# A change to a kernel

A Trainium2 kernel in raw Bass. Each change is traced through the code before it is run; then its result is given, and at the end why.

## The inputs

From the reference program:

~~~python
D_MODEL = 1024
BATCH = 1
SEQ = 1024
DEPTH = 2
DEC_BATCH = 1
DEC_SEQ = 32
PAST_LEN = 256
CHUNK = 64
A_CHUNK = 128
D_A = D_MODEL // 2
A_HEADS = 4
A_HEAD_DIM = D_A // A_HEADS
D_B = D_MODEL // 2
B_HEADS = 8
B_HEAD_DIM = D_B // B_HEADS
B_CONV = 4
LRU_C = 8.0
D_C = D_MODEL
C_CONV = 3
D_FF = 4 * D_MODEL
N_EVEN = (DEPTH + 1) // 2
N_ODD = DEPTH // 2
D_IN_EVEN = 2 * D_A + 2 * D_B
EPS = 1e-6
kernel_name = "hybrid_gmlp_rglru_shortconv_stream_step"
_drawn_inputs = setup_inputs
def setup_inputs(seed: int = 0) -> dict:
    key = jax.random.key(seed)
    ks = jax.random.split(key, 32)
    nrm = lambda k, shape, s: jax.random.normal(k, shape, jnp.float32) * s
    gain = lambda k, shape: 1.0 + 0.05 * jax.random.normal(k, shape, jnp.float32)
    a_init = jax.random.uniform(ks[19], (N_EVEN, D_B), jnp.float32, 0.9, 0.999)
    return {
        'x_prompt': nrm(ks[0], (BATCH, SEQ, D_MODEL), 1.0),
        'x_sample': nrm(ks[1], (DEC_BATCH, DEC_SEQ, D_MODEL), 1.0),
        'cache_b_conv': nrm(ks[2], (N_EVEN, DEC_BATCH, B_CONV - 1, D_B), 1.0),
        'state_b_h': nrm(ks[3], (N_EVEN, DEC_BATCH, D_B), 0.5),
        'cache_c_conv': nrm(ks[4], (N_ODD, DEC_BATCH, C_CONV - 1, D_C), 1.0),
        'norm_mix_pre': gain(ks[5], (DEPTH, D_MODEL)),
        'norm_mix_post': gain(ks[6], (DEPTH, D_MODEL)),
        'norm_ffn_pre': gain(ks[7], (DEPTH, D_MODEL)),
        'norm_ffn_post': gain(ks[8], (DEPTH, D_MODEL)),
        'w_in_even': nrm(ks[9], (N_EVEN, D_MODEL, D_IN_EVEN), D_MODEL ** -0.5),
        'a_v_gain': gain(ks[10], (N_EVEN, D_A)),
        'a_w_s': nrm(ks[11], (N_EVEN, A_HEADS, A_CHUNK, A_CHUNK), A_CHUNK ** -0.5),
        'a_b_s': 1.0 + 0.1 * jax.random.normal(ks[12], (N_EVEN, A_HEADS, A_CHUNK), jnp.float32),
        'b_conv_w': nrm(ks[13], (N_EVEN, B_CONV, D_B), B_CONV ** -0.5),
        'b_conv_b': nrm(ks[14], (N_EVEN, D_B), 0.01),
        'b_wa': nrm(ks[15], (N_EVEN, B_HEADS, B_HEAD_DIM, B_HEAD_DIM), B_HEAD_DIM ** -0.5),
        'b_ba': nrm(ks[16], (N_EVEN, D_B), 0.1),
        'b_wx': nrm(ks[17], (N_EVEN, B_HEADS, B_HEAD_DIM, B_HEAD_DIM), B_HEAD_DIM ** -0.5),
        'b_bx': nrm(ks[18], (N_EVEN, D_B), 0.1),
        'b_lambda': jnp.log(a_init) - jnp.log1p(-a_init),
        'w_out_even': nrm(ks[20], (N_EVEN, D_A + D_B, D_MODEL), (D_A + D_B) ** -0.5),
        'c_w_in': nrm(ks[21], (N_ODD, D_MODEL, 3 * D_C), D_MODEL ** -0.5),
        'c_conv_w': nrm(ks[22], (N_ODD, C_CONV, D_C), C_CONV ** -0.5),
        'c_w_out': nrm(ks[23], (N_ODD, D_C, D_MODEL), D_C ** -0.5),
        'mlp_up': nrm(ks[24], (DEPTH, D_MODEL, D_FF), D_MODEL ** -0.5),
        'mlp_down': nrm(ks[25], (DEPTH, D_FF, D_MODEL), D_FF ** -0.5),
    }
def setup_inputs(seed=0):
    import zlib
    import numpy as np
    out = dict(_drawn_inputs(seed))
    spreads = {}
    factors = {}
    for name, (base, spread) in spreads.items():
        noise = np.random.default_rng([zlib.crc32(name.encode()), seed]).standard_normal(out[name].shape)
        drawn = base * np.exp(spread * noise) if base else spread * noise
        out[name] = __import__('jax').numpy.asarray(drawn.astype(out[name].dtype))
    for name, factor in factors.items():
        out[name] = (out[name] * factor).astype(out[name].dtype)
    return out
~~~

## The kernel

This version passes the check below. Parts that the changes do not touch are left out, as marked.

~~~python
from contextlib import ExitStack
import concourse.bass as bass
from concourse import mybir
P = 128
D = 1024
SEQ = 1024
DEC = 32
TOK = SEQ + DEC
NT = 3
TT = TOK // NT
KC = D // P
FF = 4096
GROUPS = FF // D
HALF = D // 2
HC = HALF // P
# ... lines 16 to 35 left out
LB = (CB - 1) + SEQ + (CB - 1) + DEC
# ... lines 37 to 39 left out
PB = (CC - 1) + SEQ + (CC - 1) + DEC
# ... lines 41 to 52 left out
def build(nc, A, O):
    with ExitStack() as ctx:
# ... lines 55 to 79 left out
        sq_sum = place("sq_sum", [P, TOK], F32)
# ... lines 81 to 84 left out
        eps = place("eps", [P, 1], F32)
# ... lines 86 to 95 left out
        v_sq = place("v_sq", [P, 9], F32)
        v_root = place("v_root", [P, 9], F32)
        v_rstd = place("v_rstd", [P, 9], F32)
        x_rows = place("x_rows", [P, SEQ // P, D], F32, at_h_hi)
        x_rows_s = place("x_rows_s", [DEC, D], F32, at_h_lo)
# ... lines 101 to 105 left out
        v_tok = place("v_tok", [P, SEQ // P, HALF], F32, at_h_lo)
# ... lines 107 to 115 left out
        v_tok_s = place("v_tok_s", [DEC, HALF], F32, o + HALF * 4)
        ws_t = place("ws_t", [P, HC, P], F32, o + 2 * HALF * 4)
        v_gain_bc = place("v_gain_bc", [P, HALF], F32, o + 3 * HALF * 4)
        assert o + 4 * HALF * 4 <= at_f + CH * 4
# ... lines 120 to 124 left out
        y_rows_s = place("y_rows_s", [DEC, D], F32, at_h_lo)
# ... lines 126 to 131 left out
        w_gained = sem("w_gained")
# ... lines 133 to 159 left out
        rs_ready = sem("rs_ready")
# ... lines 161 to 182 left out
        ws_ok = sem("ws_ok")
        ws_masked = sem("ws_masked")
        vt_pe = sem("vt_pe")
        vt_ok = sem("vt_ok")
        v_ss = sem("v_ss")
        v_rt = sem("v_rt")
# ... lines 189 to 204 left out
        G_MIX_PRE, G_FFN_PRE, G_MIX_POST, G_FFN_POST = 0, 2, 4, 6
# ... lines 206 to 227 left out
        def slots(eng, base, first, n, split_next, work, next_gained):
            inner, after = next_gained
            def gain_of(c):
                return None if inner is None else inner + c
            with eng.Fori(first // 2, n // 2 - 1) as i:
                for s in range(2):
                    c = 2 * i + s
                    split_next(base + c + 1, 1 - s, base // 2 + i + s + 1, gain_of(c + 1))
                    work(base + c, s, c)
            for c in (n - 2, n - 1):
                s = c % 2
                split_next(base + c + 1, 1 - s, (base + c + 1) // 2 + 1, gain_of(c + 1) if s == 0 else after)
# ... lines 240 to 242 left out
        def _(sp):
# ... lines 244 to 265 left out
            sp.dma_start(v_gain_bc[:, :], A["a_v_gain"].to_broadcast([P, HALF])).then_inc(s_in, 16)
# ... lines 267 to 270 left out
            sp.dma_start(O["v"][0, 0], v_tok_s[:, :]).then_inc(out_dma, 16)
# ... lines 272 to 282 left out
                for q in range(6):
                    part = (1, 2, 0)[q % 3]
                    panel_at(ODD_IN + 6 * i + q, q % 2, rows(A["c_w_in"][0], 0, part * KC + 2 * i + q // 3))
            pairs(ODD_OUT, 8, A["c_w_out"][0], 0)
            mlp_loads(1)
            sp.wait_ge(t_ok, 1)
            r = 0
            for name, n, chunks in (("bconv_p", CB - 1, HC), ("bconv_s", CB - 1, HC), ("bh_p", 1, HC), ("bh_s", 1, HC),
                                    ("cconv_p", CC - 1, KC), ("cconv_s", CC - 1, KC)):
                dst = O[name][0] if n == 1 else O[name][0, 0]
                sp.dma_start(dst.rearrange("r (c p) -> (r c) p", p=P), tail_rows[r:r + n * chunks, :]
                             ).then_inc(out_dma, 16)
                r += n * chunks
            yp = O["y_prompt"][0].rearrange("(n p) d -> p n d", p=P)
            for n in range(SEQ // P):
                sp.wait_ge(y_a, n + 1)
                sp.wait_ge(y_b, n + 1)
                sp.dma_start(yp[:, n, :], y_rows[:, n, :]).then_inc(out_dma, 16)
            sp.wait_ge(y_a, 9)
            sp.wait_ge(y_b, 9)
            sp.dma_start(O["y_sample"][0], y_rows_s[:, :]).then_inc(out_dma, 16)
            sp.wait_ge(out_dma, 16 * (1 + 6 + SEQ // P + 1))
        @block.gpsimd
        def _(pool):
            nc.gpsimd.memset(ones[:, :], 1.0).then_inc(consts, 1)
            nc.gpsimd.memset(ident[:, :], 0.0).then_inc(consts, 1)
            nc.gpsimd.memset(eps[:, :], EPS).then_inc(consts, 1)
            pool.wait_ge(consts, 3)
            nc.gpsimd.affine_select(out=ident[:, :], in_=ident[:, :], compare_op=ALU.not_equal, fill=1.0, base=0,
                                    pattern=[[-1, P]], channel_multiplier=1).then_inc(consts, 1)
            def gain(s, load, g):
                pool.wait_ge(w_in[s], 16 * load)
                raw = w_raw[s][:, :].rearrange("p (k n) -> p k n", k=KC)
                vector = vecs[:, V_GAIN + g * KC:V_GAIN + (g + 1) * KC]
                nc.gpsimd.tensor_tensor(raw, raw, vector.unsqueeze(2).to_broadcast([P, KC, P]),
                                        ALU.mult).then_inc(w_gained, 1)
            def gain_of(p, g):
                gain(p % 2, p // 2 + 1, g)
            def join_x(b, last):
                pool.wait_ge(pe_tile, done(last, 2))
                for k in range(KC):
                    c = slice(k * TOK, (k + 1) * TOK)
                    nc.gpsimd.tensor_tensor(x_sum[:, c], x_hi[:, c].bitcast(F32), x_lo[:, c].bitcast(F32),
                                            ALU.add).then_inc(xs, 1)
            def add_f(b, t):
                for k in range(KC):
                    pool.wait_ge(upd_a, 24 * b + 8 * t + k + 1)
                    pool.wait_ge(xs, 8 * b + k + 1)
                    nc.gpsimd.tensor_tensor(pt(x_sum, k, t), pt(x_sum, k, t), pt(f, k, t), ALU.add).then_inc(upd_x, 1)
            def sum_squares(u):
                dst = sq_sum[:, TT:2 * TT]
                for k in range(1, KC):
                    pool.wait_ge(upd_act, 2 * (24 * u + 8 + k + 1))
                    wait(pool, acc_pool, 7 * u + k - 1)
                    a = pt(f, 0, 1) if k == 1 else dst
                    nc.gpsimd.tensor_tensor(dst, a, pt(f, k, 1), ALU.add).then_inc(acc_pool, 1)
            def update(b, next_panel=None, g=None):
                for t in range(NT):
                    add_f(b, t)
                if b < 3:
                    gain_of(next_panel + 2, g)
                    sum_squares(b + 1)
            pool.wait_ge(x0_a, 3)
            pool.wait_ge(x0_b, 3)
            for k in range(KC):
                nc.gpsimd.tensor_tensor(pt(f, k, 0), pt(x_sum, k, 0), pt(x_sum, k, 0), ALU.mult).then_inc(x0_sq, 1)
            pool.wait_ge(c_ok, 1)
            gain_of(0, G_MIX_PRE)
            gain_of(1, G_MIX_PRE)
            pool.wait_ge(x0_t, 10)
            nc.gpsimd.memset(gate_w[:, :, :, :], 0.0).then_inc(zeros, 1)
# ... lines 354 to 365 stand in the diff
                    j = (p - 3) // 2
                    pool.wait_ge(gate_act, 6 * j + 6)
                    nc.gpsimd.tensor_tensor(ig[:, :], ig[:, :], xc[:, :], ALU.mult).then_inc(lru_pool, 1)
                if p in (4, 6, 8, 10):
                    j = p // 2 - 2
                    pool.wait_ge(lru_act, 3 * j + 3)
                    pool.wait_ge(lru_dve, 4 * j + 3)
                    nc.gpsimd.tensor_tensor(q[:, :], q[:, :], lru_t[:, :], ALU.mult).then_inc(lru_pool, 1)
                    pool.wait_ge(lru_pool, 3 * j + 2)
                    nc.gpsimd.tensor_tensor(q[:, :], q[:, :], ig[:, :], ALU.mult).then_inc(lru_pool, 1)
                if p >= 8:
                    c = p - 8
                    buf, m = (hr, c) if c < 4 else (spatial, c - 4)
                    ch = 4 + c if c < 4 else c - 4
                    for t in range(NT):
                        n = 3 * c + t
                        tile = buf[:, m, t * TT:(t + 1) * TT]
                        pool.wait_ge(gelued, 12 + n + 1)
                        if c < 4 and t == 0:
                            pool.wait_ge(scanned, 2 * c + 2)
                            pool.wait_ge(tails, 2 * HC + 2 * c + 2)
                        if c >= 4 and t == 0:
                            pool.wait_ge(sgu_ok, 3 * (c - 4) + 3)
                        nc.gpsimd.tensor_tensor(tile, tile, gelu[p % 2][:, t * TT:(t + 1) * TT],
                                                ALU.mult).then_inc(mix_mul, 1)
                        pool.wait_ge(mix_mul, n + 1)
                        pool.wait_ge(mix_high, n + 1)
                        nc.gpsimd.tensor_tensor(pt(h_lo, ch, t), tile, pt(h_hi, ch, t).bitcast(F32),
                                                ALU.subtract).then_inc(mix_ready, 1)
            def mlp_gains(l):
                g, base = G_FFN_PRE + l, MLP[l]
                gain_of(base + 3, g)
                with pool.Fori(2, 4) as i:
                    for s in range(2):
                        gain(s, base // 2 + 1 + i, g)
                for group in range(1, GROUPS):
                    with pool.Fori(0, 4) as i:
                        for s in range(2):
                            gain(s, base // 2 + 8 * group + 1 + i, g)
            def end_phase(b, last_read, next_panel=None, g=None):
                join_x(b, last_read)
                if b < 3:
                    gain_of(next_panel, g)
                    gain_of(next_panel + 1, g)
                update(b, next_panel, g)
            end_phase(0, EVEN_OUT - 1, MLP[0], G_FFN_PRE)
            mlp_gains(0)
            end_phase(1, MLP[0] + 55, ODD_IN, G_MIX_PRE + 1)
            pool.wait_ge(acc_pool, 7 * 3)
            pool.wait_ge(acc_dve, 2 * 3)
            for i in range(2):
                nc.gpsimd.memset(cp[i][:, 0:CC - 1], 0.0).then_inc(czeros, 1)
            def odd_panel(p, s, c, q, kind, load):
                if load is not None:
                    gain(1 - s, load, G_MIX_PRE + 1)
                if kind == 1:
                    for t in range(NT):
                        pool.wait_ge(evac, done(p, t))
                        for (o0, n, tok, smp) in tile_pieces(t):
                            dst = (PS + CC - 1) if smp else (CC - 1 + tok)
                            nc.gpsimd.tensor_tensor(cp[q][:, dst:dst + n], tmp[t][:, o0:o0 + n], cg[q][:, tok:tok + n],
                                                    ALU.mult).then_inc(cp_ok, 1)
                if kind == 2:
                    pool.wait_ge(cconv, 3 * c + 3)
                    for t in range(NT):
                        pool.wait_ge(evac, done(p, t))
                        for j, (o0, n, tok, smp) in enumerate(tile_pieces(t)):
                            y = cy[q][:, (PS if smp else tok):(PS if smp else tok) + n]
                            m = 24 + 4 * c + t + j
                            nc.gpsimd.tensor_tensor(y, tmp[t][:, o0:o0 + n], y, ALU.mult).then_inc(mix_mul, 1)
                            pool.wait_ge(mix_mul, m + 1)
# ... lines 437 to 453 left out
        def _(pe):
# ... lines 455 to 479 left out
            def col_sums(n, t):
                wait(pe, rooted, n)
                for j in range(NJ):
                    c0 = t * TT + j * JW
                    last = nc.tensor.matmul(ps[0:JW, M0, j:j + 1], sq_sum[:, c0:c0 + JW], ones[:, 0:1],
                                            start=True, stop=True)
                last.then_inc(col, 1)
            def spread(n, t):
                pe.wait_ge(diag, n + 1)
                wait(pe, rs_ready, n)
# ... lines 490 to 572 left out
            for k in range(KC):
                last = nc.tensor.transpose(ps[:, M0, k * DEC:(k + 1) * DEC], x_rows_s[:, k * P:(k + 1) * P],
                                           ident[0:DEC, 0:DEC])
# ... lines 576 to 583 left out
            def even_after(p):
                if p == 2:
                    pe.wait_ge(s_in, 32)
                    pe.wait_ge(rs_ready, 3)
# ... lines 588 to 590 left out
                if p == 11:
                    pe.wait_ge(v_ok, 9)
                    pe.wait_ge(ws_masked, 1)
                    for h in range(HC):
                        for part in range(3):
# ... lines 596 to 598 left out
                            if part < 2:
                                for q in range(4):
                                    m = 4 * part + q
                                    last = nc.tensor.matmul(ps[:, b, q * P:(q + 1) * P], v_tok[:, m, h * P:(h + 1) * P],
                                                            ws_t[:, h, :], start=True, stop=True)
                            else:
                                last = nc.tensor.matmul(ps[:, b, 0:DEC], v_tok_s[:, h * P:(h + 1) * P],
                                                        ws_t[0:DEC, h, 0:DEC], start=True, stop=True)
                            last.then_inc(sgu_pe, 1)
            def gate(j, n):
                g, t = 1 - n // 3, n % 3
                n += 6 * j
                if n == 6 * j:
# ... lines 612 to 614 left out
                    wait(pe, vt_ok, 3 * (2 * j - 2))
# ... lines 616 to 618 left out
            def values_to_rows(c, half):
                g = gelu[c % 2]
                if half == 0:
                    pe.wait_ge(gate_act, 6 * ((c + 4) // 2))
                    wait(pe, vt_ok, 3 * c)
# ... lines 624 to 629 left out
                else:
                    pe.wait_ge(vt_ok, 3 * c + 1)
                    last = nc.tensor.transpose(ps[0:DEC, M0, 0:P], g[:, SEQ:TOK], ident[:, :])
# ... lines 633 to 676 left out
            for n in range(9):
                w = P if n < 8 else DEC
# ... lines 679 to 688 left out
        def _(act):
# ... lines 690 to 702 left out
            def high(p, s, load, gained):
                if gained is None:
                    act.wait_ge(w_in[s], 16 * load)
                else:
                    act.wait_ge(w_gained, gained + 1)
# ... lines 708 to 711 left out
            def rs_root(n):
                act.wait_ge(col, n + 1)
                wait(act, inverted, n)
                nc.scalar.activation(root[0:JW, :], ps[0:JW, M0, 0:NJ], ACT.Sqrt, bias=eps[0:JW, 0:1],
                                     scale=1.0 / D).then_inc(rooted, 1)
            def rs_copy(n, t):
                act.wait_ge(bc, n + 1)
                nc.scalar.copy(rstd[:, t * TT:(t + 1) * TT], ps[:, M1, 0:TT]).then_inc(rs_ready, 1)
            def split_x(u, t, k0=0, k1=KC):
                for k in range(k0, k1):
# ... lines 722 to 724 left out
                    nc.scalar.activation(pt(f, k, t), pt(x_sum, k, t), ACT.Square).then_inc(upd_act, 1)
            def square_out(n, p, m, t):
                act.wait_ge(evac, done(p, t))
                wait(act, f_acc, n - 1 if isinstance(p, int) and p - p % 2 in PAIRED else n - 2)
                nc.scalar.activation(tmp[t][:, :], pt(f, m, t), ACT.Square).then_inc(f_sq, 1)
# ... lines 730 to 768 left out
                rs_copy(post_n(b, 2), 2)
                if b < 3:
                    split_x(b + 1, 1, 6, 8)
                    split_x(b + 1, 2)
            def relu_split(n, p, c, t):
                act.wait_ge(evac, done(p, t))
                nc.scalar.activation(tmp[t][:, :], tmp[t][:, :], ACT.Square).then_inc(h_sq, 1)
                act.wait_ge(h_sq, n + 1)
                nc.scalar.copy(pt(h_hi, c, t), tmp[t][:, :]).then_inc(h_high, 1)
            def mlp(l, u, next_panel=None):
                for g in range(GROUPS):
                    base = MLP[l] + 16 * g
                    n0 = 96 * l + 24 * g
                    def work(p, s, c, n0=n0):
                        for t in range(NT):
                            relu_split(n0 + 3 * c + t, p, c, t)
                    if g == 0:
                        high_of(base + 2, True)
                        for t in range(NT):
                            rs_root(pre_n(u, t))
                            rs_copy(pre_n(u, t), t)
                            for s in range(2):
                                relu_split(n0 + 2 * t + s, base + s, s, t)
                    up = gained_index(base)
                    slots(act, base, 2 if g == 0 else 0, 8, high, work, (up, None))
                    d = base + 8
                    if g < GROUPS - 1:
                        slots(act, d, 0, 8, high, lambda p, s, c: None, (None, up + 8))
                out_squares(2 * l + 1, MLP[l] + 56)
                end_phase(2 * l + 1, next_panel)
            act.wait_ge(consts, 4)
            xk = x_sum[:, :].rearrange("p (k n) -> p k n", k=KC)
            for n in range(SEQ // P):
                act.wait_ge(x0_t, n + 1)
                nc.scalar.copy(xk[:, 4:8, n * P:(n + 1) * P],
                               ps[:, 2 * (n % 3) + 1, :].rearrange("p (k n) -> p k n", k=4)).then_inc(x0_b, 1)
                if n == 2:
                    act.wait_ge(x0_a, 3)
                    act.wait_ge(x0_b, 3)
                    for k in range(KC):
                        nc.scalar.copy(pt(x_hi, k, 0), pt(x_sum, k, 0)).then_inc(upd_act, 2)
                if n == 5:
                    act.wait_ge(c_t, 1)
                    nc.scalar.copy(vecs[:, :], ps[:, M1, 0:V_ROWS]).then_inc(c_ok, 1)
                    act.wait_ge(x0_a, 6)
                    act.wait_ge(x0_b, 6)
                    split_x(0, 1, 0, 4)
            act.wait_ge(c_t, 2)
            nc.scalar.copy(caches[:, :], ps[:, M1, 0:CACHE_ROWS]).then_inc(c_ok, 1)
            high_of(0, True)
            split_x(0, 1, 4, 8)
            high_of(1, True)
            act.wait_ge(x0_a, 9)
            act.wait_ge(x0_b, 8)
            split_x(0, 2)
            act.wait_ge(c_ok, 1)
            nc.scalar.activation(soft[:, 0, :], vecs[:, V_LAMBDA:V_LAMBDA + HC], ACT.Abs).then_inc(soft_act, 1)
            act.wait_ge(soft_act, 1)
            nc.scalar.activation(soft[:, 1, :], soft[:, 0, :], ACT.Exp, scale=-1.0).then_inc(soft_act, 1)
            def conv_rows(j):
                act.wait_ge(evac, done(j, 2))
                act.wait_ge(pad_in, 1)
                nc.scalar.copy(tail_b[:, 0, :, j], xb_pad[:, j, SEQ:SEQ + CB - 1]).then_inc(tails, 1)
                nc.scalar.copy(tail_b[:, 1, :, j], xb_pad[:, j, LB - (CB - 1):LB]).then_inc(tails, 1)
            xc, q, ig, rc = lru
            act.wait_ge(zeros, 2)
            act.wait_ge(c_ok, 2)
            nc.scalar.copy(xb_pad[:, :, LS:LS + CB - 1], cache_b.rearrange("p r c -> p c r")).then_inc(pad_in, 1)
            high_of(2, True)
            for t in range(NT):
                rs_root(pre_n(0, t))
# ... lines 840 to 845 stand in the diff
                    act.wait_ge(ws_pe, 1)
                    nc.scalar.copy(ws_t[:, :, :].rearrange("p h j -> p (h j)"), ps[:, M1, :]).then_inc(ws_ok, 1)
                if p in (2, 3):
                    conv_rows(p)
                if p in (3, 5, 7, 9):
                    j = (p - 3) // 2
                    act.wait_ge(gate_act, 6 * j + 6)
                    if j == 0:
                        act.wait_ge(soft_ok, SOFT_STEPS)
                    nc.scalar.activation(rc[:, :], q[:, :], ACT.Exp, scale=soft[:, 8, j:j + 1]).then_inc(lru_act, 1)
                    act.wait_ge(lru_act, 3 * j + 1)
                    nc.scalar.activation(q[:, :], q[:, :], ACT.Tanh, scale=soft[:, 7, j:j + 1]).then_inc(lru_act, 1)
                if 5 <= p < 9:
                    c = p - 5
                    for half in range(2):
                        act.wait_ge(vt_pe, 3 * c + half + 1)
                        nc.scalar.copy(v_tok[:, 4 * half:4 * half + 4, c * P:(c + 1) * P],
                                       ps[:, M0 + half, :].rearrange("p (n j) -> p n j", n=4)).then_inc(vt_ok, 1)
                if p in (3, 5, 7, 9):
                    j = (p - 3) // 2
                    act.wait_ge(lru_act, 3 * j + 2)
                    act.wait_ge(lru_dve, 4 * j + 2)
                    nc.scalar.activation(q[:, :], q[:, :], ACT.Sqrt, scale=4.0).then_inc(lru_act, 1)
                if 5 <= p < 9:
                    c = p - 5
                    act.wait_ge(vt_pe, 3 * c + 3)
                    nc.scalar.copy(v_tok_s[:, c * P:(c + 1) * P], ps[0:DEC, M0, 0:P]).then_inc(vt_ok, 1)
                if p in (5, 7, 9, 11):
                    j = (p - 5) // 2
                    act.wait_ge(scanned, 2 * j + 2)
                    nc.scalar.copy(tail[:, T_H + j:T_H + j + 1], hr[:, j, SEQ - 1:SEQ]).then_inc(tails, 1)
                    nc.scalar.copy(tail[:, T_H + HC + j:T_H + HC + j + 1], hr[:, j, TOK - 1:TOK]).then_inc(tails, 1)
                if p >= 4:
                    for t in range(NT):
                        n = 3 * (p - 4) + t
                        act.wait_ge(evac, done(p, t))
                        if 6 <= p < 10:
                            act.wait_ge(vt_pe, 3 * (p - 5))
                        if p >= 10:
                            act.wait_ge(mix_mul, 3 * (p - 9))
                        nc.scalar.activation(gelu[p % 2][:, t * TT:(t + 1) * TT], tmp[t][:, :],
                                             ACT.Gelu_apprx_tanh).then_inc(gelued, 1)
                        if p >= 8:
                            c = p - 8
                            buf, m = (hr, c) if c < 4 else (spatial, c - 4)
                            ch = 4 + c if c < 4 else c - 4
                            act.wait_ge(mix_mul, 3 * c + t + 1)
                            nc.scalar.copy(pt(h_hi, ch, t), buf[:, m, t * TT:(t + 1) * TT]).then_inc(mix_high, 1)
                if p in (2, 4, 6, 8):
                    j = p // 2 - 1
                    for o in range(2):
                        g = 1 - o
                        for t in range(3):
                            n = 6 * j + 3 * o + t
                            act.wait_ge(gate_pe, n + 1)
                            if t == 0 and j > 0:
                                if o == 0:
                                    act.wait_ge(lru_pool, 3 * j)
                                else:
                                    act.wait_ge(scanned, 2 * j)
# ... lines 906 to 925 stand in the diff
            def odd_pad(c, q):
                act.wait_ge(czeros, 2)
                wait(act, cconv, 3 * c - 3)
                nc.scalar.copy(cp[q][:, PS:PS + CC - 1].unsqueeze(2), cache_c[:, :, ds(c, 1)]).then_inc(cpad_in, 1)
            def odd_tail(c, q):
                act.wait_ge(cp_ok, 4 * c + 4)
                nc.scalar.copy(tail_c[:, 0, :, ds(c, 1)], cp[q][:, SEQ:SEQ + CC - 1].unsqueeze(2)).then_inc(ctails, 1)
                nc.scalar.copy(tail_c[:, 1, :, ds(c, 1)], cp[q][:, PB - (CC - 1):PB].unsqueeze(2)).then_inc(ctails, 1)
            def odd_high(c, q):
                for t in range(NT):
                    for j, (o0, n, tok, smp) in enumerate(tile_pieces(t)):
                        act.wait_ge(mix_mul, 24 + 4 * c + t + j + 1)
                        y = cy[q][:, (PS if smp else tok):(PS if smp else tok) + n]
                        nc.scalar.copy(h_hi[:, ds(c * TOK + tok, n)], y).then_inc(mix_high, 1)
            def odd_panel(i, k, has_high=True, has_gain=True):
                p, c, q = ODD_IN + 6 * i + k, 2 * i + k // 3, k // 3
                if has_high:
                    high(p + 1, 1 - k % 2, ODD_IN // 2 + 3 * i + (k + 1) // 2 + 1, 48 + 6 * i + k + 1 if has_gain else None)
                if k % 3 == 0:
                    odd_pad(c, q)
                if k % 3 == 1:
                    odd_tail(c, q)
                if k % 3 == 2:
                    odd_high(c, q)
            high_of(ODD_IN + 2, True)
            for t in range(NT):
                rs_root(pre_n(2, t))
                rs_copy(pre_n(2, t), t)
            odd_pad(0, 0)
            odd_tail(0, 0)
            for k in range(2, 6):
                odd_panel(0, k)
            with act.Fori(1, KC // 2 - 1) as i:
                for k in range(6):
                    odd_panel(i, k)
            for k in range(6):
                odd_panel(KC // 2 - 1, k, has_gain=k < 5)
            out_squares(2, ODD_OUT)
            end_phase(2, MLP[1])
            mlp(1, 3)
            act.wait_ge(t_pe, 1)
            nc.scalar.copy(tail_rows[:, :], ps[0:T_COLS, M0, 0:P]).then_inc(t_ok, 1)
            for n in range(9):
                w = P if n < 8 else DEC
                dst = y_rows[:, n, 512:D] if n < 8 else y_rows_s[:, 512:D]
                act.wait_ge(y_pe, 2 * n + 2)
                nc.scalar.copy(dst, ps[0:w, 2 * (n % 3) + 1, :]).then_inc(y_b, 1)
        @block.vector
        def _(dve):
            steps = [0]
            def link(ins):
                ins.then_inc(soft_ok, 1)
                steps[0] += 1
                dve.wait_ge(soft_ok, steps[0])
            def softplus():
                dve.wait_ge(soft_act, 2)
                e, z, z2, poly = soft[:, 1, :], soft[:, 2, :], soft[:, 3, :], soft[:, 4, :]
                link(nc.vector.tensor_scalar(soft[:, 0, :], e, 2.0, None, ALU.add))
                link(nc.vector.reciprocal(soft[:, 5, :], soft[:, 0, :]))
                link(nc.vector.tensor_tensor(z, e, soft[:, 5, :], ALU.mult))
                link(nc.vector.tensor_tensor(z2, z, z, ALU.mult))
                link(nc.vector.tensor_scalar(poly, z2, 1.0 / 15, 1.0 / 13, ALU.mult, ALU.add))
                for odd in (11, 9, 7, 5, 3, 1):
                    link(nc.vector.tensor_tensor(poly, poly, z2, ALU.mult))
                    link(nc.vector.tensor_scalar(poly, poly, 1.0 / odd, None, ALU.add))
                link(nc.vector.tensor_tensor(poly, poly, z, ALU.mult))
                link(nc.vector.tensor_scalar(soft[:, 6, :], vecs[:, V_LAMBDA:V_LAMBDA + HC], -1.0, 0.0, ALU.mult,
                                             ALU.max))
                link(nc.vector.scalar_tensor_tensor(soft[:, 6, :], poly, 2.0, soft[:, 6, :], ALU.mult, ALU.add))
                link(nc.vector.tensor_scalar(soft[:, 7, :], soft[:, 6, :], 4.0, None, ALU.mult))
                link(nc.vector.tensor_scalar(soft[:, 8, :], soft[:, 6, :], -8.0, None, ALU.mult))
                assert steps[0] == SOFT_STEPS
# ... lines 998 to 1015 left out
            def sum_squares(u, t):
# ... lines 1017 to 1021 left out
                nc.vector.tensor_reduce(sq_sum[:, t * TT:(t + 1) * TT], squares, mybir.AxisListType.X, ALU.add
# ... lines 1023 to 1029 left out
            def update(b, t, k0=0, k1=KC):
                if k0 == 0:
                    dve.wait_ge(rs_ready, post_n(b, t) + 1)
# ... lines 1033 to 1040 left out
            def add_out(n, p, s, m, t, copy, stat):
# ... lines 1042 to 1047 left out
                if stat:
                    dst = sq_sum[:, t * TT:(t + 1) * TT]
# ... lines 1050 to 1088 left out
            def begin_phase(u, base, evacuate):
                sum_squares(u, 0)
                low_of(base + 2)
                for t in range(NT):
# ... lines 1093 to 1095 left out
                    dve.wait_ge(rs_ready, pre_n(u, t) + 1)
# ... lines 1097 to 1106 left out
            def mlp(l, u, next_panel=None):
                for g in range(GROUPS):
                    base = MLP[l] + 16 * g
                    n0 = 96 * l + 24 * g
                    def up(p, s, c, n0=n0):
                        for t in range(NT):
                            relu(n0 + 3 * c + t, p, s, c, t)
                    def down(p, s, c, g=g):
                        for t in range(NT):
                            add_out(None, p, s, c, t, g == 0, False)
                    if g == 0:
                        begin_phase(u, base, lambda p, s, t, n0=n0: relu(n0 + 2 * t + s, p, s, s, t))
                    slots(dve, base, 2 if g == 0 else 0, 8, low, up, (None, None))
                    if g < GROUPS - 1:
                        slots(dve, base + 8, 0, 8, low, down, (None, None))
                out_chunks(2 * l + 1, MLP[l] + 56, False)
                end_phase(2 * l + 1, False, next_panel)
            xk = x_sum[:, :].rearrange("p (k n) -> p k n", k=KC)
            for n in range(SEQ // P):
                dve.wait_ge(x0_t, n + 1)
                nc.vector.tensor_copy(xk[:, 0:4, n * P:(n + 1) * P],
                                      ps[:, 2 * (n % 3), :].rearrange("p (k n) -> p k n", k=4)).then_inc(x0_a, 1)
                if n == 5:
                    for k in range(KC):
                        x_low(0, 0, k)
            dve.wait_ge(x0_t, 9)
            nc.vector.tensor_copy(xk[:, :, SEQ:TOK],
                                  ps[:, M0, 0:KC * DEC].rearrange("p (k n) -> p k n", k=KC)).then_inc(x0_a, 1)
            low_of(0)
            low_of(1)
            for t in (1, 2):
                for k in range(KC):
                    x_low(0, t, k)
            xc, q, ig, rc = lru
            def xb_out(p, s, t):
                dve.wait_ge(pe_tile, done(p, t))
                dve.wait_ge(zeros, 2)
                for j, (o0, n, tok, smp) in enumerate(tile_pieces(t)):
                    dst = LS + CB - 1 if smp else CB - 1 + tok
                    ins = nc.vector.tensor_tensor(xb_pad[:, p, dst:dst + n], ps[:, s * NT + t, o0:o0 + n],
                                                  rstd[:, tok:tok + n], ALU.mult)
                ins.then_inc(evac, 1)
            def convolve(j):
                if j == 0:
                    dve.wait_ge(pad_in, 1)
                else:
                    dve.wait_ge(lru_pool, 3 * j - 2)
                dve.wait_ge(evac, done(j, 2))
                nc.vector.tensor_scalar(xc[:, :], xb_pad[:, j, 0:LV], vec(V_CONV_B + j), vec(V_BIAS + j),
                                        ALU.mult, ALU.add).then_inc(conv, 1)
                for r in range(1, CB):
                    dve.wait_ge(conv, 4 * j + r)
                    nc.vector.scalar_tensor_tensor(xc[:, :], xb_pad[:, j, r:r + LV], vec(V_CONV_B + r * HC + j),
                                                   xc[:, :], ALU.mult, ALU.add).then_inc(conv, 1)
            def decay(j):
                dve.wait_ge(lru_act, 3 * j + 1)
                nc.vector.tensor_scalar(rc[:, :], rc[:, :], 0.5, 0.5, ALU.mult, ALU.add).then_inc(lru_dve, 1)
                dve.wait_ge(lru_dve, 4 * j + 1)
                dve.wait_ge(lru_act, 3 * j + 2)
                nc.vector.scalar_tensor_tensor(lru_t[:, :], q[:, :], 1.0, rc[:, :], ALU.add, ALU.mult
                                               ).then_inc(lru_dve, 1)
                dve.wait_ge(lru_dve, 4 * j + 2)
                nc.vector.scalar_tensor_tensor(lru_t[:, :], lru_t[:, :], 2.0, rc[:, :], ALU.subtract, ALU.mult,
                                               reverse0=True).then_inc(lru_dve, 1)
                dve.wait_ge(lru_dve, 4 * j + 3)
                nc.vector.tensor_scalar(rc[:, :], lru_t[:, :], 2.0, -1.0, ALU.mult, ALU.add).then_inc(lru_dve, 1)
            def scan(j):
                dve.wait_ge(lru_dve, 4 * j + 4)
                dve.wait_ge(lru_pool, 3 * j + 3)
                nc.vector.tensor_tensor_scan(hr[:, j, 0:SEQ], rc[:, 0:SEQ], q[:, 0:SEQ], 0.0, ALU.mult,
                                             ALU.add).then_inc(scanned, 1)
                nc.vector.tensor_tensor_scan(hr[:, j, SEQ:TOK], rc[:, LS:LS + DEC], q[:, LS:LS + DEC],
# ... lines 1179 to 1185 stand in the diff
                    dve.wait_ge(gelued, 3 * (p - 4))
                for t in range(NT):
                    if p in (4, 6, 8) and t == 2:
                        convolve(p // 2 - 1)
                    if p < 4:
# ... lines 1191 to 1196 stand in the diff
                    scan(p // 2 - 2)
                if p == 10:
                    dve.wait_ge(v_rt, 2)
                    dve.wait_ge(s_in, 32)
                    nc.vector.reciprocal(v_rstd[:, 0:8], v_root[:, 0:8]).then_inc(v_inv, 1)
                    nc.vector.reciprocal(v_rstd[0:DEC, 8:9], v_root[0:DEC, 8:9]).then_inc(v_inv, 1)
                    dve.wait_ge(v_inv, 2)
                    for n in range(9):
                        rows = P if n < 8 else DEC
                        v = v_tok[:, n, :] if n < 8 else v_tok_s[:, :]
                        nc.vector.scalar_tensor_tensor(v, v, v_rstd[0:rows, n:n + 1], v_gain_bc[0:rows, :], ALU.mult,
                                                       ALU.mult).then_inc(v_ok, 1)
                if p == 11:
                    dve.wait_ge(b_in, 16)
                    for h in range(HC):
                        for part in range(3):
                            n = 3 * h + part
                            dve.wait_ge(sgu_pe, n + 1)
                            b = M0 + n % 2
                            if part < 2:
                                nc.vector.tensor_tensor(
                                    spatial[:, h, part * 512:(part + 1) * 512].rearrange("p (n i) -> p n i", n=4),
                                    ps[:, b, :].rearrange("p (n i) -> p n i", n=4),
                                    bias_bc[:, h:h + 1, :].to_broadcast([P, 4, P]), ALU.add).then_inc(sgu_ok, 1)
                            else:
                                nc.vector.tensor_tensor(spatial[:, h, SEQ:TOK], ps[:, b, 0:DEC], bias_bc[:, h, 0:DEC],
                                                        ALU.add).then_inc(sgu_ok, 1)
            out_chunks(0, EVEN_OUT, True)
            end_phase(0, True, MLP[0])
            mlp(0, 1, ODD_IN)
            def odd_out(p, s, c, q, kind, t):
                if kind == 0:
                    wait(dve, cp_ok, 4 * c - 4)
                    scaled(cg[q][:, t * TT:(t + 1) * TT], p, s, t).then_inc(evac, 1)
                elif kind == 1:
                    dve.wait_ge(mix_mul, 24 + 4 * c)
                    scaled(tmp[t][:, :], p, s, t).then_inc(evac, 1)
                else:
                    dve.wait_ge(cp_ok, 4 * c + 4)
                    scaled(tmp[t][:, :], p, s, t).then_inc(evac, 1)
            def odd_convolve(c, q):
                dve.wait_ge(cp_ok, 4 * c + 4)
                dve.wait_ge(cpad_in, c + 1)
                dve.wait_ge(mix_ready, 24 + 4 * c - (0 if isinstance(c, int) and c == 0 else 4))
                nc.vector.tensor_scalar(cy[q][:, :], cp[q][:, 0:PV], vec(V_CONV_C + c), None,
                                        ALU.mult).then_inc(cconv, 1)
                for r in range(1, CC):
                    dve.wait_ge(cconv, 3 * c + r)
                    nc.vector.scalar_tensor_tensor(cy[q][:, :], cp[q][:, r:r + PV], vec(V_CONV_C + r * KC + c),
                                                   cy[q][:, :], ALU.mult, ALU.add).then_inc(cconv, 1)
            def odd_panel(i, k):
                p, c, q, kind = ODD_IN + 6 * i + k, 2 * i + k // 3, k // 3, k % 3
                low(p + 1, 1 - k % 2)
                for t in range(NT):
                    odd_out(p, k % 2, c, q, kind, t)
                if kind == 1:
                    odd_convolve(c, q)
            begin_phase(2, ODD_IN, lambda p, s, t: odd_out(p, s, 0, 0, s, t))
            odd_convolve(0, 0)
            for k in range(2, 6):
                odd_panel(0, k)
            with dve.Fori(1, KC // 2) as i:
                for k in range(6):
                    odd_panel(i, k)
            out_chunks(2, ODD_OUT, True)
            end_phase(2, True, MLP[1])
            mlp(1, 3)
            for n in range(9):
                w = P if n < 8 else DEC
                dst = y_rows[:, n, 0:512] if n < 8 else y_rows_s[:, 0:512]
                dve.wait_ge(y_pe, 2 * n + 1)
                nc.vector.tensor_copy(dst, ps[0:w, 2 * (n % 3), :]).then_inc(y_a, 1)
# ... lines 1269 to 1276 left out
_OUTS = [("y_prompt", (1, SEQ, D)), ("y_sample", (1, DEC, D)), ("v", (1, 1, DEC, HALF)),
         ("bconv_p", (1, 1, CB - 1, HALF)), ("bh_p", (1, 1, HALF)), ("cconv_p", (1, 1, CC - 1, D)),
         ("bconv_s", (1, 1, CB - 1, HALF)), ("bh_s", (1, 1, HALF)), ("cconv_s", (1, 1, CC - 1, D))]
# ... lines 1280 to 1295 left out
~~~

## The check

Each version is built for the chip and then run in the instruction-level simulator with its race detector on. The run must end, and the outputs must be finite and agree with the reference within bounds. A version can fail by a data race, a semaphore race, a deadlock, NaN or inf, wrong values, a read of memory that it has not written, or a refusal by the build. The simulator fills memory that was never written with NaN and refuses most reads of bytes that still belong to an earlier tile.

## Change 1, to the kernel above

~~~diff
--- before.py
+++ after.py
@@ -354,12 +354,14 @@
             nc.gpsimd.memset(xb_pad[:, :, 0:CB - 1], 0.0).then_inc(zeros, 1)
             gain_of(2, G_MIX_PRE)
             sum_squares(0)
+            gain_of(3, G_MIX_PRE)
             xc, q, ig, rc = lru
             for p in range(2, 16):
-                if p + 1 < 16:
-                    gain_of(p + 1, G_MIX_PRE)
+                if p + 2 < 16:
+                    gain_of(p + 2, G_MIX_PRE)
                 if p == 2:
                     pool.wait_ge(ws_ok, 1)
+                    pool.wait_ge(w_gained, 5)
                     nc.gpsimd.memset(ws_t[64:P, :, 0:64], 0.0).then_inc(ws_masked, 1)
                     pool.wait_ge(ws_masked, 1)
                 if p in (3, 5, 7, 9):
@@ -840,6 +842,20 @@
                 rs_copy(pre_n(0, t), t)
             for p in range(2, 16):
                 high_of(p + 1, p + 1 < 16)
+                if p == 10:
+                    act.wait_ge(vt_ok, 12)
+                    act.wait_ge(rs_ready, 3)
+                    for n in range(8):
+                        nc.scalar.activation(sq_sum[:, 0:HALF], v_tok[:, n, :], ACT.Square,
+                                             accum_out=v_sq[:, n:n + 1]).then_inc(v_ss, 1)
+                        act.wait_ge(v_ss, n + 1)
+                    nc.scalar.activation(sq_sum[0:DEC, 0:HALF], v_tok_s[:, :], ACT.Square,
+                                         accum_out=v_sq[0:DEC, 8:9]).then_inc(v_ss, 1)
+                    act.wait_ge(v_ss, 9)
+                    nc.scalar.activation(v_root[:, 0:8], v_sq[:, 0:8], ACT.Sqrt, bias=eps[:, 0:1],
+                                         scale=1.0 / HALF).then_inc(v_rt, 1)
+                    nc.scalar.activation(v_root[0:DEC, 8:9], v_sq[0:DEC, 8:9], ACT.Sqrt, bias=eps[0:DEC, 0:1],
+                                         scale=1.0 / HALF).then_inc(v_rt, 1)
                 if p == 2:
                     conv_rows(0)
                     conv_rows(1)
@@ -906,20 +922,6 @@
                             dst = (q, ig)[g]
                             nc.scalar.activation(dst[:, t * LT:(t + 1) * LT], ps[:, M0 + n % 2, 0:LT], ACT.Sigmoid,
                                                  bias=vec(V_BIAS + (1 + g) * HC + j)).then_inc(gate_act, 1)
-                if p == 9:
-                    act.wait_ge(vt_ok, 12)
-                    act.wait_ge(rs_ready, 3)
-                    for n in range(8):
-                        nc.scalar.activation(sq_sum[:, 0:HALF], v_tok[:, n, :], ACT.Square,
-                                             accum_out=v_sq[:, n:n + 1]).then_inc(v_ss, 1)
-                        act.wait_ge(v_ss, n + 1)
-                    nc.scalar.activation(sq_sum[0:DEC, 0:HALF], v_tok_s[:, :], ACT.Square,
-                                         accum_out=v_sq[0:DEC, 8:9]).then_inc(v_ss, 1)
-                    act.wait_ge(v_ss, 9)
-                    nc.scalar.activation(v_root[:, 0:8], v_sq[:, 0:8], ACT.Sqrt, bias=eps[:, 0:1],
-                                         scale=1.0 / HALF).then_inc(v_rt, 1)
-                    nc.scalar.activation(v_root[0:DEC, 8:9], v_sq[0:DEC, 8:9], ACT.Sqrt, bias=eps[0:DEC, 0:1],
-                                         scale=1.0 / HALF).then_inc(v_rt, 1)
             out_squares(0, EVEN_OUT)
             end_phase(0, MLP[0])
             mlp(0, 1, ODD_IN)
@@ -1179,7 +1181,6 @@
                                              vec(V_H0 + j), ALU.mult, ALU.add).then_inc(scanned, 1)
             begin_phase(0, EVEN_IN, xb_out)
             convolve(0)
-            softplus()
             for p in range(2, 16):
                 low_of(p + 1)
                 if p >= 5:
@@ -1191,6 +1192,8 @@
                         xb_out(p, p % 2, t)
                     else:
                         scaled(tmp[t][:, :], p, p % 2, t).then_inc(evac, 1)
+                if p == 2:
+                    softplus()
                 if p in (3, 5, 7, 9):
                     decay((p - 3) // 2)
                 if p in (4, 6, 8, 10):
~~~

### Trace

1. Hunks in order.
- Pool: `gain_of(3, G_MIX_PRE)` moves before the loop. The loop gains panel p+2 instead of p+1, on `w_raw[p % 2]`, `w_in` and `w_gained`. A `wait_ge(w_gained, 5)` precedes the `ws_t` memset.
- Activation queue: the value-norm block (`sq_sum`, `v_sq`, `v_root`, `v_ss`, `v_rt`) moves from the end of p=9 to just after `high_of(11)` at p=10.
- Vector queue: `softplus()` (`soft`, `soft_ok`, `soft_act`) moves from before the loop to after the tile loop of p=2.

2. Gain count. `gain_of(0)`, `(1)`, `(2)`, `(3)` give `w_gained` 4. Trip p=2 gains panel 4 (5), p=3 gains 5 (6), p=13 gains 15 (16), and p=14 and 15 gain nothing. The total is 16, as with the old p+1 schedule, so panel p is still increment p+1. `act.wait_ge(w_gained, gained + 1)` therefore keeps its meaning, and later phases start from the same count.

3. Does `wait_ge(w_gained, 5)` ever hang? At p=2 five gains have been issued on this queue, the last just above. No later gain can meet it, because the next one stands behind the wait. It waits only for Pool's own finished work.

4. Can the gain of p+2 overwrite a panel still being read? Panel p+2 uses the slot of p. `gain` first does `pool.wait_ge(w_in[s], 16 * load)`; for p=2 that is slot 0, load 3, value 48. The multiply thus follows the arrival of panel 4. Whether that DMA waits for both splits of panel 2 is in the omitted SP lines; the value 48 at least excludes working on panel 2's bytes before their replacement.

5. Does the earlier gain close a cycle? Pool trip p needs load p+2, hence the high and low splits of p.
- Those stand at the top of trip p-1 on the other two queues; for p=2 they are `high_of(2, True)` and the `low_of(base + 2)` of `begin_phase`, both before the loops.
- At p=3, panel 5 needs the splits of 3, made at the top of p=2. Activation's `high_of(3)` needs `w_gained` 4, supplied before Pool's loop.
- At p=10, panel 12 needs the splits of 10, at the top of p=9. Vector trip 8 ends with `scan(2)`, needing `lru_pool` 9 from Pool trip 8. Pool trip 8 needs only the splits of 8.
- At p=13, panel 15 needs the splits of 13, at the top of p=12. Vector trip 11 needs `sgu_pe`, PE needs `v_ok` 9 and `ws_masked`, all from trips up to 11.

Each edge points to an earlier trip. One part is hidden: where SP places the `v` store and bias load among the panel loads. The printed lines show no wait there that precedes panel 12.

6. Value block. `vt_ok` reaches 12 at p=8 (four chunks times three), and `rs_ready` 3 comes before the loop, so both opening waits are met at p=10. Is `high_of(11)` in front harmful? It needs `w_gained` 12, which Pool now issues at trip 9, and no printed step of that needs `v_rt`. Vector p=10 waits `gelued` 18 from Activation p=9, evacuates, scans, then waits `v_rt` 2. The block precedes Activation's wait for `evac` of p=10, so nothing returns.

7. Are its buffers still free? `v_tok` covers 16384 bytes per partition of `h_lo`. Pool's writes at p=8 to 11 use chunks 4 to 7, from byte 4·1056·4 = 16896, beyond it. The scaling of `v_tok` by Vector waits `v_rt` 2, after the squares. Scratch `sq_sum[:, 0:512]` has had its norm readers finished by `rs_ready` 3, and its next Vector writer comes after the `v_rt` wait. Each square waits `v_ss` n+1 before the next rewrites the scratch, and the roots wait 9. The Trainium skill's ScalarE page allows the bias pointer and accumulator used; the operands are unchanged.

8. Softplus. It waits `soft_act` 2, issued early by Activation, which follows `c_ok` 1, so `vecs` is written. Links wait one step at a time; the VectorE page says program order alone does not make a read after write safe, and `dve.wait_ge(soft_ok, steps[0])` supplies the order. The first consumer is Activation p=3 with `wait_ge(soft_ok, SOFT_STEPS)`. Before it, Activation p=3 needs `evac` of panel 3, which Vector gives after softplus. Softplus needs nothing from that trip. The earlier `convolve(0)` has its own `pad_in` wait, following `c_ok` 2.

9. Weighing. No printed line yields a race, hang or changed value. The riskiest new access is the in-place gain of panel p+2, closed by `pool.wait_ge(w_in[s], 16 * load)`; the remaining doubt is a hang through the unseen SP order. The forecast is that the version passes.

Verdict before the run: it passes the check (chance of passing: 82 in 100).

### Result

The version passed the check.

## Why change 1 passed

A near version failed with a data race:

~~~text
RaceCondition: Serialization hazard (Pool instruction with Q7 core 4 writing SBUF partitions 64-79 then Pool instruction with Q7 core 0 writing SBUF partitions 64-79): the earlier instruction is Pool instruction #31 and engine Pool is only synchronized with Pool instructions through #30 when the current instruction issues; two Q7 cores both reading, or both writing, the same 16 SBUF partitions at the same time can corrupt data and hang the Pool engine (seen on trn2 hardware). Make the Pool engine wait for the earlier instruction's completion before it issues the current one.
Earlier instruction:
[cut]
~~~

From that version to this one:

~~~diff
--- before.py
+++ after.py
@@ -362,4 +362,5 @@
                 if p == 2:
                     pool.wait_ge(ws_ok, 1)
+                    pool.wait_ge(w_gained, 5)
                     nc.gpsimd.memset(ws_t[64:P, :, 0:64], 0.0).then_inc(ws_masked, 1)
                     pool.wait_ge(ws_masked, 1)
~~~

The weak place is the half-tile memset that now follows a new gain on Pool. `gain_of(p + 2, G_MIX_PRE)` at p=2 multiplies panel 4 on all 128 partitions, so Q7 core 4 writes 64-79. `ws_t[64:P, :, 0:64]` starts at partition 64 and cores are counted from there, so core 0 writes 64-79. The tensors differ, but the message forbids two cores writing the same 16 partitions at once. The Trainium skill's GPSIMD page agrees that consecutive Pool instructions are no barrier between cores.

Before the change, `gain_of(3)` was the last gain here, increment 4. Activation's `high_of(3)` waits for it before the copy that raises `ws_ok`, so `pool.wait_ge(ws_ok, 1)` carried that completion. With panel 4 gained first, `ws_ok` no longer covers the newest gain. `pool.wait_ge(w_gained, 5)` does: gains 0 to 4 make five increments.

The near version differs by that line alone, and its message names core 4 then core 0 on partitions 64-79, synchronized only through #30. #31 is likely the gain of panel 4; the printed part does not name the instruction. The following `pool.wait_ge(ws_masked, 1)` keeps the memset apart from later Pool work. The chip was not run.

The trace in hindsight. Steps 2 and 3 counted the line that decided it: five gains issued, value 5, no hang. Step 3 asked only about a hang, never what the wait protects, so the core overlap with the memset was missed.

Step 5 is false in "Pool trip 8 needs only the splits of 8": for j=2 it also waits `lru_act` 9 and `lru_dve` 11 before `lru_pool` 9. Its "Each edge points to an earlier trip" is false too: `scan(2)` in Vector trip 8 waits for `lru_pool` 9 from Pool trip 8, which is the same trip. Step 9 is false in "The riskiest new access is the in-place gain of panel p+2": it is the memset from partition 64 behind that gain.

Steps 4, 5 and 9 left the SP order to omitted lines; the pass settles the hang doubt in the simulator.

To carry over. When a Pool instruction is moved ahead of another whose operand starts at a different partition, recheck which wait proves the first one complete; a semaphore that covered the previous neighbour may not cover the new one, even when the tensors differ.
